# A change to a kernel

A Trainium2 kernel in raw Bass. Each change is traced through the code before it is run; then its result is given, and at the end why.

## The inputs

From the reference program:

~~~python
D_MODEL = 2048
BATCH = 1
SEQ = 256
DEPTH = 2
N_MIXERS = 2
HEAD_DIM = 64
N_HEADS = D_MODEL // HEAD_DIM
SWA_KV_HEADS = 8
SWA_GROUP = N_HEADS // SWA_KV_HEADS
WINDOW = 128
BLOCK = 128
ROPE_THETA = 500000.0
ROT_DIM = HEAD_DIM // 4
D_FF = int(math.ceil((8 * D_MODEL / 3) / 256) * 256)
N_SWA = (DEPTH + 1) // 2
N_FOX = DEPTH // 2
RMS_EPS = 1e-6
kernel_name = "hybrid_swa_sink_fox_swiglu_sandwich"
_drawn_inputs = setup_inputs
def setup_inputs(seed: int = 0) -> dict:
    key = jax.random.key(seed)
    ks = jax.random.split(key, 10)
    f32 = jnp.float32
    x = jax.random.normal(ks[0], (BATCH, SEQ, D_MODEL), f32)
    positions = jnp.broadcast_to(jnp.arange(SEQ, dtype=jnp.int32), (BATCH, SEQ)).astype(jnp.int32)
    norm_gains = 1.0 + 0.05 * jax.random.normal(ks[1], (DEPTH, 4, D_MODEL), f32)
    swa_in_dim = (N_HEADS + 2 * SWA_KV_HEADS) * HEAD_DIM
    swa_w_in = jax.random.normal(ks[2], (N_SWA, D_MODEL, swa_in_dim), f32) * D_MODEL ** -0.5
    swa_sinks = 0.5 * jax.random.normal(ks[3], (N_SWA, N_HEADS), f32)
    swa_w_out = jax.random.normal(ks[4], (N_SWA, N_HEADS * HEAD_DIM, D_MODEL), f32) * (N_HEADS * HEAD_DIM) ** -0.5
    fox_in_dim = 3 * N_HEADS * HEAD_DIM + N_HEADS
    fox_w_in = jax.random.normal(ks[5], (N_FOX, D_MODEL, fox_in_dim), f32) * D_MODEL ** -0.5
    fox_b_f = 2.0 + 0.5 * jax.random.normal(ks[6], (N_FOX, N_HEADS), f32)
    fox_w_out = jax.random.normal(ks[7], (N_FOX, N_HEADS * HEAD_DIM, D_MODEL), f32) * (N_HEADS * HEAD_DIM) ** -0.5
    ffn_w_gate_up = jax.random.normal(ks[8], (DEPTH, D_MODEL, 2 * D_FF), f32) * D_MODEL ** -0.5
    ffn_w_down = jax.random.normal(ks[9], (DEPTH, D_FF, D_MODEL), f32) * D_FF ** -0.5
    return {"x": x, "positions": positions, "norm_gains": norm_gains,
            "swa_w_in": swa_w_in, "swa_sinks": swa_sinks, "swa_w_out": swa_w_out,
            "fox_w_in": fox_w_in, "fox_b_f": fox_b_f, "fox_w_out": fox_w_out,
            "ffn_w_gate_up": ffn_w_gate_up, "ffn_w_down": ffn_w_down}
def setup_inputs(seed=0):
    import zlib
    import numpy as np
    out = dict(_drawn_inputs(seed))
    spreads = {}
    factors = {}
    for name, (base, spread) in spreads.items():
        noise = np.random.default_rng([zlib.crc32(name.encode()), seed]).standard_normal(out[name].shape)
        drawn = base * np.exp(spread * noise) if base else spread * noise
        out[name] = __import__('jax').numpy.asarray(drawn.astype(out[name].dtype))
    for name, factor in factors.items():
        out[name] = (out[name] * factor).astype(out[name].dtype)
    return out
~~~

## The kernel

This version passes the check below. Parts that the changes do not touch are left out, as marked.

~~~python
from contextlib import ExitStack
import concourse.bass as bass
import numpy as np
from concourse import mybir
from concourse.alu_op_type import AluOpType as ALU
F32 = mybir.dt.float32
F32R = mybir.dt.float32r
I32 = mybir.dt.int32
ACT = mybir.ActivationFunctionType
AX = mybir.AxisListType
P = 128
D = 2048
SEQ = 256
NT = SEQ // P
KT = D // P
CH = 512
NC_D = D // CH
DH = 64
NH = D // DH
GH = CH // DH
NG = NH // GH
# ... lines 22 to 25 left out
HALF = ROT // 2
# ... lines 27 to 31 left out
UT = 16
STEPS = NT * UT
RING = 24
STAGE = 8
PAIR = 2
NSTAGE = STAGE // PAIR
LOOP_UNITS = 3
LT = LOOP_UNITS * UT
SWA_UNITS = 2 + NG
FOX_UNITS = 3 * NG
U_SWA = 0
U_SWA_OUT = U_SWA + SWA_UNITS
U_FFN = [U_SWA_OUT + NC_D, 0]
U_FOX = U_FFN[0] + 3 * FG
# ... lines 46 to 53 stand in the diff
X_STEPS = (8, 11, 14, 18)
X_REST_STEPS = (10, 13, 16, 20)
# ... lines 56 to 62 stand in the diff
    if not last:
        return s // UT, s % UT
    if s < 24:
        return s // 12, s % 12
    return (s - 24) // 4, 12 + s % 4
def transposes_in_order():
    number = {}
    def use(*key):
        number[key] = len(number)
# ... lines 72 to 93 stand in the diff
TR = transposes_in_order()
TR_LOOP = TR[("qk", U_FOX + 6, 0)] - TR[("qk", U_FOX + 3, 0)]
def build(nc, x, positions, norm_gains, swa_w_in, swa_sinks, swa_w_out,
          fox_w_in, fox_b_f, fox_w_out, ffn_w_gate_up, ffn_w_down, out):
    with ExitStack() as ctx:
        def sb(name, shape, dt=F32):
            return ctx.enter_context(nc.sbuf_tensor(name, shape, dt))
        def sem(name):
            return ctx.enter_context(nc.semaphore(name))
        ring_hi = sb("ring_hi", [P, RING, CH], F32R)
        ring_lo = sb("ring_lo", [P, RING, CH], F32R)
        stage = sb("stage", [P, STAGE, CH])
        x_sb = sb("x_sb", [P, NT, D])
        a_hi = sb("a_hi", [P, KT, SEQ], F32R)
        a_lo = sb("a_lo", [P, KT, SEQ], F32R)
        ident = sb("ident", [P, P])
        mask = sb("mask", [P, 3, P])
# ... lines 111 to 114 left out
        sinks_p = sb("sinks_p", [P, NH])
        b_f = sb("b_f", [P, NH])
        ones = sb("ones", [P, 1])
        inv_freq = sb("inv_freq", [P, HALF])
        half_pow = sb("half_pow", [P, 1])
        pos_i = sb("pos_i", [P, NT], I32)
        pos_f = sb("pos_f", [P, NT])
        ssq = sb("ssq", [P, NT, NC_D])
        xsq = sb("xsq", [P, NT])
        post_ms = sb("post_ms", [P, NT])
        post_r = sb("post_r", [P, NT])
        pre_ms = sb("pre_ms", [P, NT])
        pre_r = sb("pre_r", [P, NT])
        carrier = sb("carrier", [P, 1])
# ... lines 129 to 136 stand in the diff
        base = arena.manual_sbuf_range[0] if arena.manual_sbuf_range else nc.lookup_mloc(arena).addr
        base = (base + 127) // 4096 * 4096 + 3968 if base % 4096 > 3968 else base // 4096 * 4096 + 3968
        def at(name, offset, shape, dt=F32):
            return nc.alloc_sbuf_tensor_at(name, shape, dt, offset=base + offset)
        o_t = at("o_t", 0, [P, KT, SEQ])
        stg = at("stg", 16 * KB, [P, NT, CH])
# ... lines 143 to 151 stand in the diff
        h_hi = at("h_hi", 0, [P, 4, SEQ], F32R)
        h_lo = at("h_lo", 4 * KB, [P, 4, SEQ], F32R)
        h_sb = at("h_sb", 8 * KB, [P, NT, CH])
        fg_raw = at("fg_raw", 0, [P, KT, NH])
        fg_hi = at("fg_hi", 2 * KB, [P, KT, NH], F32R)
        fg_lo = at("fg_lo", 4 * KB, [P, KT, NH], F32R)
        tri = at("tri", 6 * KB, [P, P])
        fz = at("fz", 7 * KB, [P, 6, NT, NH])
        cum_t = at("cum_t", 9 * KB, [NH, SEQ])
        rope_tmp = at("rope_tmp", 41 * KB, [P, GH, ROT])
        gains_in = at("gains_in", 0, [P, P])
        trig = at("trig", 1 * KB, [P, 8, NT, HALF])
        bank = [ctx.enter_context(nc.psum_tensor(f"bank{b}", [P, CH], F32)) for b in range(8)]
        main = bank[0:4]
        o_ps, tr_ps = bank[2], bank[3]
        s_ps = bank[4:6]
        xt_ps = bank[6:8]
        x_ps = [bank[b] for b in (6, 7, 4, 5)]
        x_loaded = [sem(f"x_loaded{n}") for n in range(NT * NC_D)]
        gains_loaded, pos_loaded, sinks_loaded, bf_loaded, sinks_turned = (
            sem(n) for n in ("gains_loaded", "pos_loaded", "sinks_loaded", "bf_loaded", "sinks_turned"))
        consts_made, gains_tr, gains_made, trig_step, rope_made = (sem(n) for n in ("consts_made", "gains_tr", "gains_made", "trig_step", "rope_made"))
        ident_made, rope_part = sem("ident_made"), sem("rope_part")
        raw_loaded = [sem(f"raw_loaded{k}") for k in range(NSTAGE)]
        hi_ready, lo_ready, tile_used = sem("hi_ready"), sem("lo_ready"), sem("tile_used")
        proj_done, proj_read, roped = sem("proj_done"), sem("proj_read"), sem("roped")
# ... lines 178 to 185 stand in the diff
        ht_done, ht_hi, ht_lo = sem("ht_done"), sem("ht_hi"), sem("ht_lo")
        down_done, y_added, y_squared = sem("down_done"), sem("y_added"), sem("y_squared")
        gb_loaded, post_sum, post_mean, post_rstd = sem("gb_loaded"), sem("post_sum"), sem("post_mean"), sem("post_rstd")
        y_gained, x_new = sem("y_gained"), sem("x_new")
        x_sum = sem("x_sum")
        x_squared, pre_mean, pre_rstd = sem("x_squared"), sem("pre_mean"), sem("pre_rstd")
        xt_done, xt_hi, xt_lo = sem("xt_done"), sem("xt_hi"), sem("xt_lo")
        fg_loaded, fg_hi_made, fg_lo_made, fg_done = sem("fg_loaded"), sem("fg_hi_made"), sem("fg_lo_made"), sem("fg_done")
        zt_read, z_done = sem("zt_read"), sem("z_done")
        fz_dve, fz_act, tri_made, cum_done, cum_made, cum_stored = (sem(n) for n in ("fz_dve", "fz_act", "tri_made", "cum_done", "cum_made", "cum_stored"))
        cum_loaded = [sem(f"cum_loaded{k}") for k in range(4)]
        biased, stored = sem("biased"), sem("stored")
        cum_dram = nc.dram_tensor("cum_scratch", (NH, SEQ), F32, kind="Internal").ap()
        def weights(u, i, pr):
            def cols(w, first, row=0):
# ... lines 201 to 204 left out
            if u < U_FFN[0]:
                G, half = divmod(pr, 2)
# ... lines 207 to 209 left out
            if u < U_FOX or u >= U_FFN[1]:
                layer = 0 if u < U_FOX else 1
                g, part = divmod(u - U_FFN[layer], 3)
# ... lines 213 to 218 left out
            if u < U_FOX_OUT:
                c, part = divmod(u - U_FOX, 3)
                return cols(fox_w_in[0], c * CH + (D, 2 * D, 0)[part] + i * CH)
            return cols(fox_w_out[0], CH * (u - U_FOX_OUT))
        def loads_before(pair):
            turn = pair // NSTAGE + 1
# ... lines 225 to 241 left out
        def tok(t):
            return slice(t * P, (t + 1) * P)
# ... lines 244 to 260 left out
        def ffn_part(u):
            for layer in range(2):
                if U_FFN[layer] <= u < U_FFN[layer] + 3 * FG:
                    return (layer, *divmod(u - U_FFN[layer], 3))
            return None
        def attended(u):
            if 3 <= u <= 6:
                return u - 3
# ... lines 269 to 277 stand in the diff
            return u in (0, 2, 3, 4, 5) or (U_FOX <= u < U_FOX_OUT and (u - U_FOX) % 3 != 1)
        def qk_transposed(u, s):
            if u <= 1:
                return [(0, t) for t in range(NT) if (u, s) == (1, 14 + 6 * t)]
            found = []
            if holds_qk(u) and s == (28 if u == U_FOX else 24 if attended(u) is None else STD["qk0"]):
                found.append((u, 0))
            if holds_qk(u - 1) and s == (LAST if u == U_SWA_OUT or u == U_FOX_OUT else STD)["tr"]:
# ... lines 286 to 314 left out
        def _(sp):
            def load_x(t, q):
                sp.dma_start(x_sb[:, t, col(q)], x[0, tok(t), col(q)]).then_inc(x_loaded[2 * q + t], 16)
            def unit(u, i):
                for pr in range(UT // PAIR):
                    if u == 0:
                        load_x(pr % 2, pr // 2)
                    pair = u * (UT // PAIR) + pr
                    slot = pair % NSTAGE
                    if pair >= NSTAGE:
                        sp.wait_ge(raw_loaded[slot], 16)
                        sp.wait_ge(lo_ready, PAIR * (pair - NSTAGE + 1) + LT * i)
                    to = stage[:, slot * PAIR:(slot + 1) * PAIR, :]
                    if U_SWA_OUT <= u < U_FFN[0]:
                        for a, rows in enumerate(weights(u, i, pr)):
                            sp.dma_start(to[DH * a:DH * (a + 1)], rows).then_inc(raw_loaded[slot], 16)
# ... lines 331 to 333 left out
            for t in range(NT):
                for q in range(NC_D):
                    sp.wait_ge(x_new, 8 * 3 + 4 * t + q + 1)
                    sp.dma_start(out[0, tok(t), col(q)], x_sb[:, t, col(q)]).then_inc(stored, 16)
            sp.wait_ge(stored, 16 * NT * NC_D)
        @block.scalar
        def _(act):
            act.dma_start(gains_in[:, :], norm_gains.rearrange("l g (k p) -> (l g k) p", p=P)).then_inc(gains_loaded, 16)
            def round_tile(u, i, j):
                n = u * UT + j
                pair = n // PAIR
                if j % PAIR == 0:
                    act.wait_ge(raw_loaded[pair % NSTAGE], loads_before(pair) + 16 * LT // STAGE * i)
# ... lines 347 to 350 left out
                if row is None:
                    nc.scalar.activation(ring_hi[:, n % RING, :], src, ACT.Identity).then_inc(hi_ready, 1)
# ... lines 353 to 355 left out
            def x_heads(b, t, q):
                n, ps = x_part(b, t, q)
                act.wait_ge(xt_done, n + 1)
                nc.scalar.activation(a_hi[:, 4 * q:4 * q + 4, tok(t)],
                                     ps[:, :].rearrange("p (k m) -> p k m", k=4), ACT.Identity).then_inc(xt_hi, 1)
            def x_squares(b, t):
                act.wait_ge(xt_done, x_part(b, t, NC_D - 1)[0] + 1)
                nc.scalar.activation(y_sb[:, t, :], x_sb[:, t, :], ACT.Square, accum_out=xsq[:, t:t + 1]).then_inc(x_squared, 1)
            def chunk_squares(t, q):
                nc.scalar.activation(y_sb[:, t, col(q)], x_sb[:, t, col(q)], ACT.Square,
                                     accum_out=ssq[:, t, q:q + 1]).then_inc(x_squared, 1)
            def read_projection(u, i, t):
                wait_swept(act, u, i, t)
                n = out_chunk(u)
                if n is not None:
                    nc.scalar.activation(y_sb[:, t, col(n)], main[t][:, :], ACT.Identity)
                    nc.scalar.activation(main[t][:, :], main[t][:, :], ACT.Square,
                                         accum_out=ssq[:, t, n:n + 1]).then_inc(proj_read, 1)
                    return
                act.wait_ge(pre_rstd, (0 if u < U_FOX else 4) + t + 1)
                if is_v(u):
                    if u > U_FOX + 1:
                        act.wait_ge(pv_done, 2 * (NG + (u - U_FOX) // 3) + 2 * i)
                    dst = v_sb[:, t, :]
                else:
                    before = stg_before(u, t)
                    if before is not None:
                        act.wait_ge(tr_done, before + 1 + TR_LOOP * i)
                    dst = stg[:, t, :]
                src = main[t][:, :]
                if 0 < u < U_FOX and not is_v(u):
                    dst = dst.rearrange("p (h a d) -> p a h d", a=2, d=DH)
                    src = src.rearrange("p (a h d) -> p a h d", a=2, d=DH)
                nc.scalar.activation(dst, src, ACT.Identity, scale=pre_r[:, t:t + 1]).then_inc(proj_read, 1)
# ... lines 390 to 417 stand in the diff
                    for k in range(KT):
                        nc.scalar.activation(fg_hi[:, k, :], fg_raw[:, k, :], ACT.Identity,
                                             scale=g_t[:, 4 * KT + k:4 * KT + k + 1]).then_inc(fg_hi_made, 1)
                if s == FG_STEPS["exp"]:
                    act.wait_ge(fz_dve, 2)
                    nc.scalar.activation(fz[:, 2], fz[:, 1], ACT.Exp).then_inc(fz_act, 1)
                    act.wait_ge(fz_act, 1)
                    nc.scalar.activation(fz[:, 3], fz[:, 2], ACT.Ln, bias=1.0).then_inc(fz_act, 1)
            def unit(u, i):
                ffn = ffn_part(u)
                G = attended(u)
                when = LAST if u in (U_SWA_OUT, U_FOX_OUT) else STD
                first_of_ffn = ffn and ffn[1:] == (0, 0)
                for s in range(STEPS):
# ... lines 432 to 437 left out
                    if ffn is None:
                        if u in (U_SWA_OUT, U_FOX_OUT):
                            for kp, t in LATE_O.get(s, ()):
                                o_heads(0 if u < U_FOX else 1, kp, t)
                            if s == 28:
                                read_projection(u, i, 0)
                        elif u > 0 and s == 16:
                            read_projection(u, i, 0)
# ... lines 446 to 461 stand in the diff
                        if part == 1 and s in (0, 2):
                            t = s // 2
                            wait_swept(act, u - 1, i, t)
                            act.wait_ge(pre_rstd, 2 * (2 * layer + 1) + t + 1)
# ... lines 466 to 469 left out
                        if (part, s) in ((1, 21), (2, 5)):
                            t = 0 if part == 1 else 1
                            act.wait_ge(ht_done, 2 * f + t + 1 + 2 * i)
                            nc.scalar.activation(h_hi[:, :, tok(t)], xt_ps[t][:, :].rearrange("p (k m) -> p k m", k=4),
                                                 ACT.Identity).then_inc(ht_hi, 1)
# ... lines 475 to 492 left out
            def squares_of_y(b, t, n):
                f = (b // 2) * FG - 1
                act.wait_ge(y_added, 8 * f + 4 * t + n + 1)
                nc.scalar.activation(main[n][:, :], y_sb[:, t, col(n)], ACT.Square,
                                     accum_out=ssq[:, t, n:n + 1]).then_inc(y_squared, 1)
# ... lines 498 to 512 left out
        def _(dve):
            def rest_tile(u, i, j):
# ... lines 515 to 517 left out
                src, hi, lo = stage[:, n % STAGE, :], ring_hi[:, n % RING, :].bitcast(F32), ring_lo[:, n % RING, :]
                if row is None:
                    nc.vector.tensor_tensor(lo, src, hi, ALU.subtract).then_inc(lo_ready, 1)
                else:
                    nc.vector.scalar_tensor_tensor(out=lo, in0=src, scalar=g_t[:, row * KT + j:row * KT + j + 1], in1=hi,
                                                   op0=ALU.mult, op1=ALU.subtract).then_inc(lo_ready, 1)
            def x_rests(b, t, q):
                n, ps = x_part(b, t, q)
                dve.wait_ge(xt_hi, n + 1)
                hi = a_hi[:, 4 * q:4 * q + 4, tok(t)].bitcast(F32)
                nc.vector.tensor_tensor(a_lo[:, 4 * q:4 * q + 4, tok(t)], ps[:, :].rearrange("p (k m) -> p k m", k=4),
                                        hi, ALU.subtract).then_inc(xt_lo, 1)
            def x_mean(b, t):
                if b == 0:
                    dve.wait_ge(x_squared, NT * NC_D)
                    nc.vector.tensor_reduce(xsq[:, t:t + 1], ssq[:, t, :], AX.X, ALU.add).then_inc(x_sum, 1)
# ... lines 534 to 536 left out
                nc.vector.tensor_scalar(pre_ms[:, t:t + 1], xsq[:, t:t + 1], 1.0 / D, EPS, ALU.mult, ALU.add).then_inc(pre_mean, 1)
            def y_mean(b, t):
# ... lines 539 to 542 left out
                nc.vector.tensor_reduce(post_ms[:, t:t + 1], ssq[:, t, :], AX.X, ALU.add).then_inc(post_sum, 1)
                dve.wait_ge(post_sum, 2 * (b - 1) + t + 1)
                nc.vector.tensor_scalar(post_ms[:, t:t + 1], post_ms[:, t:t + 1], 1.0 / D, EPS, ALU.mult, ALU.add).then_inc(post_mean, 1)
            def y_gain(b, t, q):
# ... lines 547 to 551 left out
                nc.vector.tensor_tensor(y_sb[:, t, col(q)], y_sb[:, t, col(q)], g_b[:, col(q)], ALU.mult).then_inc(y_gained, 1)
            def residual_sum(b, t, q):
# ... lines 554 to 556 left out
                nc.vector.scalar_tensor_tensor(out=x_sb[:, t, col(q)], in0=y_sb[:, t, col(q)], scalar=post_r[:, t:t + 1],
                                               in1=x_sb[:, t, col(q)], op0=ALU.mult, op1=ALU.add).then_inc(x_new, 1)
            def read_transposed(u, i, t):
                n = TR[("qk", u, t)]
                dve.wait_ge(tr_done, n + 1 + TR_LOOP * i)
# ... lines 562 to 573 stand in the diff
                b = (2 * m + a) % 4
                j = head_slot(G, m, a)
                if G < NG:
                    if G > 0 or m >= 2:
                        dve.wait_ge(pt_done, n - 3 if m >= 2 else GH * G)
                    init = sinks[:, GH * G + 4 * a + m:GH * G + 4 * a + m + 1]
                    add = mask[:, :, :].rearrange("p a b -> p (a b)")
                else:
# ... lines 582 to 618 stand in the diff
                    for k in range(KT):
                        dve.wait_ge(fg_hi_made, k + 1)
                        nc.vector.scalar_tensor_tensor(out=fg_lo[:, k, :], in0=fg_raw[:, k, :],
                                                       scalar=g_t[:, 4 * KT + k:4 * KT + k + 1], in1=fg_hi[:, k, :].bitcast(F32),
                                                       op0=ALU.mult, op1=ALU.subtract).then_inc(fg_lo_made, 1)
                if s == FG_STEPS["copy"]:
                    dve.wait_ge(fg_done, 1)
                    nc.vector.tensor_copy(cum_t[:, :], s_ps[0][0:NH, 0:SEQ]).then_inc(zt_read, 1)
                if s == FG_STEPS["z"]:
# ... lines 628 to 635 left out
                    nc.vector.scalar_tensor_tensor(out=fz[:, 1], in0=fz[:, 0], scalar=-1.0, in1=fz[:, 0],
                                                   op0=ALU.mult, op1=ALU.min).then_inc(fz_dve, 1)
# ... lines 638 to 641 left out
            def read_cumulated():
                dve.wait_ge(cum_done, 1)
                dve.wait_ge(z_done, 1)
                nc.vector.tensor_scalar(cum_t[:, :], s_ps[0][0:NH, 0:SEQ], -1.0 / SCALE, None, ALU.mult).then_inc(cum_made, 1)
            def unit(u, i):
                ffn = ffn_part(u)
                G = attended(u)
                when = LAST if u in (U_SWA_OUT, U_FOX_OUT) else STD
                for s in range(STEPS):
# ... lines 651 to 677 left out
                    if ffn is None:
# ... lines 679 to 682 left out
                        if u in (U_SWA_OUT, U_FOX_OUT):
                            layer = 0 if u < U_FOX else 1
                            for kp, t in LATE_O.get(s, ()):
                                o_rests(layer, kp, t)
                        if U_FOX <= u <= U_FOX + 1:
                            forget_gate(s + STEPS * (u - U_FOX))
# ... lines 689 to 710 stand in the diff
                        if (part, s) in ((1, 17), (2, 1)):
                            t = 0 if part == 1 else 1
                            dve.wait_ge(gate_read, 2 * f + t + 1 + 2 * i)
                            wait_swept(dve, u if part == 1 else u - 1, i, t)
                            nc.vector.scalar_tensor_tensor(out=h_sb[:, t, :], in0=main[2 + t][:, :], scalar=pre_r[:, t:t + 1],
                                                           in1=h_sb[:, t, :], op0=ALU.mult, op1=ALU.mult).then_inc(hidden, 1)
                        if (part, s) in ((1, 22), (2, 6)):
                            t = 0 if part == 1 else 1
                            dve.wait_ge(ht_hi, 2 * f + t + 1 + 2 * i)
                            nc.vector.tensor_tensor(h_lo[:, :, tok(t)], xt_ps[t][:, :].rearrange("p (k m) -> p k m", k=4),
                                                    h_hi[:, :, tok(t)].bitcast(F32), ALU.subtract).then_inc(ht_lo, 1)
# ... lines 722 to 728 left out
            def add_y(u, f, i, g, k):
                t, n = divmod(k, NC_D)
                wait_swept(dve, u, i, t, n)
                dst = y_sb[:, t, col(n)]
                if g == 0:
                    nc.vector.tensor_copy(dst, main[n][:, :]).then_inc(y_added, 1)
                else:
                    dve.wait_ge(y_added, 8 * (f - 1) + k + 1 + 8 * i)
                    nc.vector.tensor_tensor(dst, main[n][:, :], dst, ALU.add).then_inc(y_added, 1)
# ... lines 738 to 768 left out
            nc.vector.tensor_copy(g_t[:, :], tr_ps[:, 0:P]).then_inc(gains_made, 1)
# ... lines 770 to 778 left out
            for h in range(2):
                part = slice(h * HALF, (h + 1) * HALF)
# ... lines 781 to 786 left out
            nc.vector.tensor_copy(sinks_p[:, :].rearrange("p (g m a) -> p g m a", g=NG, a=2),
                                  sinks[:, :].rearrange("p (g a m) -> p g m a", g=NG, a=2)).then_inc(sinks_turned, 1)
# ... lines 789 to 795 left out
        def _(pool):
            nc.gpsimd.memset(ident[:, :], 0.0).then_inc(ident_made, 1)
# ... lines 798 to 817 left out
            def rstd(src, dst, t, meaned, count, done):
                pool.wait_ge(meaned, count)
                nc.gpsimd.tensor_tensor(dst[:, t:t + 1], src[:, t:t + 1], half_pow[:, :], ALU.pow).then_inc(done, 1)
            def post(b, t):
                rstd(post_ms, post_r, t, post_mean, 2 * (b - 1) + t + 1, post_rstd)
            def rope(u, t):
# ... lines 824 to 829 left out
                c = rope_c[:, t, :].unsqueeze(1).to_broadcast([P, GH, ROT])
                s1 = rope_s[:, t, 0:HALF].unsqueeze(1).to_broadcast([P, GH, HALF])
                s2 = rope_s[:, t, HALF:ROT].unsqueeze(1).to_broadcast([P, GH, HALF])
                nc.gpsimd.tensor_tensor(tmp[:, :, 0:HALF], v[:, :, HALF:ROT], s1, ALU.mult)
                nc.gpsimd.tensor_tensor(tmp[:, :, HALF:ROT], v[:, :, 0:HALF], s2, ALU.mult).then_inc(rope_part, 1)
                n = 2 * (2 * r + t)
                pool.wait_ge(rope_part, n + 1)
# ... lines 837 to 850 stand in the diff
            def bias(c, i, j):
                n = GH * c + j
                pool.wait_ge(cum_loaded[j % 4], 16 * (GH // 4 * c + j // 4 + 1) + 16 * (GH // 4) * i)
# ... lines 854 to 871 stand in the diff
            for t in range(NT):
                rstd(pre_ms, pre_r, t, pre_mean, t + 1, pre_rstd)
# ... lines 874 to 885 stand in the diff
                load_gains(2 * layer + 1)
                for b in (2 * layer + 1, 2 * layer + 2):
                    post(b, 0)
# ... lines 889 to 898 left out
                if layer == 0:
# ... lines 900 to 906 left out
                    pool.wait_ge(y_gained, 16)
                    with pool.Fori(0, NG) as c:
                        for j in range(4):
# ... lines 910 to 917 stand in the diff
            def product(dst, hi_a, lo_a, hi_w, lo_w, start, stop):
                nc.tensor.matmul(dst, hi_a, hi_w, start=start, stop=False)
                nc.tensor.matmul(dst, hi_a, lo_w, start=False, stop=False)
                return nc.tensor.matmul(dst, lo_a, hi_w, start=False, stop=stop)
# ... lines 922 to 932 left out
            def free_tr(n, i):
                if n >= 1:
                    pe.wait_ge(tr_read, n + TR_LOOP * i)
            def transpose_qk(u, i, t):
                if u < U_FOX:
                    pe.wait_ge(roped, 2 * max(u - 1, 0) + t + 1)
                else:
                    pe.wait_ge(proj_read, 2 * mixer_unit(u) + t + 1 + 6 * i)
                free_tr(TR[("qk", u, t)], i)
# ... lines 942 to 954 stand in the diff
                if m == 0:
                    pe.wait_ge(tr_read, TR[("qk", qk_unit(G), 1)] + 1 + TR_LOOP * i)
                if n >= 2:
                    pe.wait_ge(row_maxed, n + GH * i)
                b = G if G < NG else m
                for lo, hi, keys in ((0, P, P), (P, SEQ, SEQ)):
                    for a in range(2):
                        rows = slice(DH * a, DH * (a + 1))
                        last = nc.tensor.matmul(s_ps[a][:, lo:lo + keys], q_t[rows, m, lo:hi], k_t[rows, b, 0:keys], start=True, stop=True)
                        if lo:
                            last.then_inc(scored, 1)
# ... lines 966 to 981 stand in the diff
                            pe.wait_ge(pt_read, n + a + 1 + GH * i)
                        v0 = DH * (2 * G + a) if G < NG else DH * (2 * m + a)
                        dst = o_ps[DH * a:DH * (a + 1), SEQ * (m % 2) + P * part:SEQ * (m % 2 + 1)]
                        last = nc.tensor.matmul(dst, v_sb[:, part, v0:v0 + DH], prob_t[:, a, lo:hi], start=part == 0, stop=part == 1)
                if m % 2:
                    last.then_inc(pv_done, 1)
            def qk_unit(G):
                return 2 + G if G < NG else U_FOX + 3 * (G - NG) + 2
# ... lines 990 to 1005 left out
            def cumulate():
                pe.wait_ge(fz_dve, 3)
                pe.wait_ge(tri_made, 2)
                dst = s_ps[0]
                nc.tensor.matmul(dst[0:NH, 0:P], fz[:, 4, 0, :], tri[:, :], start=True, stop=True)
                nc.tensor.matmul(dst[0:NH, P:SEQ], fz[:, 4, 0, :], ones[:, :].to_broadcast([P, P]), start=True, stop=False)
                nc.tensor.matmul(dst[0:NH, P:SEQ], fz[:, 4, 1, :], tri[:, :], start=False, stop=True).then_inc(cum_done, 1)
            def input_block(u, s, t, j, last_order):
# ... lines 1014 to 1016 left out
                if last_order and j % 2 == 0:
                    pe.wait_ge(ot_lo[t], 8 * (0 if u < U_FOX else 1) + j // 2 + 1)
            def accumulator(u, i, t, j):
# ... lines 1020 to 1029 left out
                layer, g, part = ffn
                f = layer * FG + g
                if part < 2:
                    n = 2 * part + t
                    if j == 0:
                        if g > 0:
                            pe.wait_ge(y_added, 8 * (f - 1) + 4 + n + 1 + 8 * i)
                        elif part == 0:
                            pe.wait_ge(proj_read, 2 * mixer_unit(U_FFN[layer] - 1) + t + 1)
# ... lines 1039 to 1048 left out
            def unit(u, i):
# ... lines 1050 to 1052 left out
                when = LAST if last_order else STD
                down = ffn is not None and ffn[2] == 2
                for s in range(STEPS):
# ... lines 1056 to 1062 left out
                    dst = accumulator(u, i, t, j)
                    a_h, a_l, k = (h_hi, h_lo, j % 4) if down else (a_hi, a_lo, j)
                    n_k = 4 if down else KT
                    last = product(dst[:, :], a_h[:, k, tok(t)], a_l[:, k, tok(t)], ring_hi[:, n % RING, :], ring_lo[:, n % RING, :],
# ... lines 1067 to 1069 left out
                    elif k == n_k - 1:
                        if ffn is None:
                            done = proj_done
                        else:
# ... lines 1074 to 1092 stand in the diff
                        if s + STEPS * (u - U_FOX) == FG_STEPS["gate"]:
                            forget_gate()
                        if s + STEPS * (u - U_FOX) == FG_STEPS["turn"]:
                            transpose_gates()
# ... lines 1097 to 1112 left out
            nc.tensor.transpose(tr_ps[:, 0:P], gains_in[:, :], ident[:, :]).then_inc(gains_tr, 1)
# ... lines 1114 to 1127 left out
~~~

## The check

Each version is built for the chip and then run in the instruction-level simulator with its race detector on. The run must end, and the outputs must be finite and agree with the reference within bounds. A version can fail by a data race, a semaphore race, a deadlock, NaN or inf, wrong values, a read of memory that it has not written, or a refusal by the build. The simulator fills memory that was never written with NaN and refuses most reads of bytes that still belong to an earlier tile.

## Change 1, to the kernel above

~~~diff
--- before.py
+++ after.py
@@ -46,8 +46,8 @@
 U_FOX_OUT = U_FOX + FOX_UNITS
 U_FFN[1] = U_FOX_OUT + NC_D
 U_END = U_FFN[1] + 3 * FG
-STD = dict(tr=4, first=6, every=4, o0=18, qk0=21, o1=26)
-LAST = dict(tr=2, first=3, every=3, o0=12, o1=18)
+STD = dict(tr=4, first=6, every=4, norm=4, turn=6, pv=8, qk0=21)
+LAST = dict(tr=4, first=6, every=3, norm=3, turn=5, pv=7)
 HP = GH // 2
 X0_STEPS = (22, 24, 26, 28)
 X0_REST_STEPS = (24, 26, 28, 30)
@@ -56,7 +56,7 @@
 FG_STEPS = dict(split=34, gate=42, copy=44, turn=46, z=48, exp=50, log=52, cumulate=56, read=57)
 EARLY_O = {20 + 2 * kp: kp for kp in range(5)}
 LATE_O = {0: [(5, 0), (0, 1)], 2: [(1, 1)], 4: [(2, 1)], 6: [(3, 1)], 8: [(4, 1)], 10: [(5, 1)],
-          20: [(6, 0), (6, 1)], 24: [(7, 0), (7, 1)]}
+          16: [(6, 0), (6, 1)], 22: [(7, 0), (7, 1)]}
 def step_order(s, first=False, last=False):
     if first:
         return s // 4 % 2, s // 8 * 4 + s % 4
@@ -72,22 +72,14 @@
     for u in range(SWA_UNITS + 1):
         if u in (1, 3, 4, 5, 6):
             use("qk", {1: 0}.get(u, u - 1), 1)
-        if u >= 3:
-            use("o", u - 3, 0)
         if u in (0, 2, 3, 4, 5):
             use("qk", u, 0)
-        if u >= 3:
-            use("o", u - 3, 1)
     for c in range(NG + 1):
         u = U_FOX + 3 * c
         if c > 0:
             use("qk", u - 1, 1)
-            use("o", NG + c - 1, 0)
         if c < NG:
             use("qk", u, 0)
-        if c > 0:
-            use("o", NG + c - 1, 1)
-        if c < NG:
             use("qk", u, 1)
             use("qk", u + 2, 0)
     return number
@@ -129,8 +121,6 @@
         row_mx = sb("row_mx", [P, GH, NT])
         neg_mx = sb("neg_mx", [P, GH, NT])
         den = sb("den", [P, GH, NT])
-        sink_e = sb("sink_e", [P, GH, NT])
-        den_all = sb("den_all", [P, GH, NT])
         rden = sb("rden", [P, GH, NT])
         KB = 1024
         arena = sb("arena", [P, 51 * 1024 // 4])
@@ -143,9 +133,8 @@
         v_sb = at("v_sb", 20 * KB, [P, NT, CH])
         k_t = at("k_t", 24 * KB, [P, GH // 2, SEQ])
         q_t = at("q_t", 28 * KB, [P, GH // 2, SEQ])
-        prob = at("prob", 32 * KB, [P, 4, 3 * P])
-        prob_t = at("prob_t", 38 * KB, [P, 2, 3 * P])
-        rden_w = at("rden_w", 45 * KB, [P, NT, CH // 2])
+        prob = at("prob", 32 * KB, [P, 4, 3 * P + NT])
+        prob_t = at("prob_t", 45 * KB, [P, 2, 3 * P])
         cum_b = at("cum_b", 41 * KB, [P, 4, SEQ])
         y_sb = at("y_sb", 16 * KB, [P, NT, D])
         g_b = at("g_b", 32 * KB, [P, D])
@@ -178,8 +167,7 @@
         tr_done, tr_read = sem("tr_done"), sem("tr_read")
         scored, row_maxed, maxed, exped = sem("scored"), sem("row_maxed"), sem("maxed"), sem("exped")
         pt_done, pt_read, pv_done = sem("pt_done"), sem("pt_read"), sem("pv_done")
-        sink_diff, sink_exp, den_added, den_inverted = (sem(n) for n in ("sink_diff", "sink_exp", "den_added", "den_inverted"))
-        divided, den_wide = sem("divided"), sem("den_wide")
+        sink_set, den_inverted, normed, o_read = (sem(n) for n in ("sink_set", "den_inverted", "normed", "o_read"))
         ot_hi = [sem(f"ot_hi{t}") for t in range(NT)]
         ot_lo = [sem(f"ot_lo{t}") for t in range(NT)]
         gate_done, gate_read, up_done, hidden = sem("gate_done"), sem("gate_read"), sem("up_done"), sem("hidden")
@@ -269,9 +257,18 @@
             if U_FOX + 3 <= u <= U_FOX_OUT and (u - U_FOX) % 3 == 0:
                 return NG + (u - U_FOX) // 3 - 1
             return None
-        def pair_step(when, s, k):
-            m, rest = divmod(s - when["first"], when["every"])
-            return m - k if rest == 0 and 0 <= m - k < HP else None
+        def pair_step(when, s, stage=None):
+            m, rest = divmod(s - when["first"] - (when[stage] if stage else 0), when["every"])
+            return m if rest == 0 and 0 <= m < HP else None
+        def columns(t, sink=False):
+            first = t * (P + 1)
+            return slice(first, first + (t + 1) * P + sink)
+        def outputs_read(G, half):
+            return 2 * (G - G // NG) + half
+        def head_outputs(kp, t):
+            if kp // 2 == NG - 1:
+                return o_ps[:, :].rearrange("p (k m) -> p k m", k=2)[:, :, tok(t)]
+            return o_t[:, 2 * kp:2 * kp + 2, tok(t)]
         def head_slot(G, m, a):
             return 2 * m + a
         def holds_qk(u):
@@ -390,28 +387,33 @@
             def exponentials(G, i, m, a):
                 n = GH * G + 2 * m + a
                 act.wait_ge(maxed, n + 1 + GH * i)
+                sink = G < NG
+                if sink:
+                    act.wait_ge(sink_set, HP * G + m + 1)
                 b = (2 * m + a) % 4
                 j = head_slot(G, m, a)
-                nc.scalar.activation(prob[:, b, 0:P], prob[:, b, 0:P], ACT.Exp, bias=neg_mx[:, j, 0:1],
-                                     accum_out=den[:, j, 0:1])
-                nc.scalar.activation(prob[:, b, P:3 * P], prob[:, b, P:3 * P], ACT.Exp, bias=neg_mx[:, j, 1:2],
-                                     accum_out=den[:, j, 1:2]).then_inc(exped, 1)
-            def sink_terms(G, g4):
-                if G < NG:
-                    act.wait_ge(sink_diff, 2 * G + g4 + 1)
-                    nc.scalar.activation(sink_e[:, 4 * g4:4 * g4 + 4, :], sink_e[:, 4 * g4:4 * g4 + 4, :],
-                                         ACT.Exp).then_inc(sink_exp, 1)
-            def read_spread(G, i, g4):
-                act.wait_ge(tr_done, TR[("o", G, g4)] + 1 + TR_LOOP * i)
+                for t in range(NT):
+                    cols = columns(t, sink)
+                    last = nc.scalar.activation(prob[:, b, cols], prob[:, b, cols], ACT.Exp, bias=neg_mx[:, j, t:t + 1],
+                                                accum_out=den[:, j, t:t + 1])
+                last.then_inc(exped, 1)
+            def read_probabilities(G, i, m):
+                for a in range(2):
+                    act.wait_ge(pt_done, GH * G + 2 * m + a + 1 + GH * i)
+                    nc.scalar.activation(prob_t[:, a, :], xt_ps[a][:, 0:3 * P], ACT.Identity).then_inc(pt_read, 1)
+            def read_output(G, i, g4):
+                act.wait_ge(pv_done, 2 * G + g4 + 1 + 2 * i)
                 first = 4 * (G % NG) + 2 * g4 + 4 * i
-                nc.scalar.activation(o_t[:, bass.ds(first, 2), :], tr_ps[:, :].rearrange("p (k m) -> p k m", k=2),
-                                     ACT.Identity).then_inc(tr_read, 1)
+                nc.scalar.activation(o_t[:, bass.ds(first, 2), :], o_ps[:, :].rearrange("p (k m) -> p k m", k=2),
+                                     ACT.Identity).then_inc(o_read, 1)
             def o_heads(layer, kp, t):
                 G, g4 = divmod(kp, 2)
-                act.wait_ge(divided, 2 * (NG * layer + G) + g4 + 1)
+                if G == NG - 1:
+                    act.wait_ge(pv_done, 2 * (NG * layer + G) + g4 + 1)
+                else:
+                    act.wait_ge(o_read, outputs_read(NG * layer + G, g4) + 1)
                 wait_swept(act, (U_SWA_OUT, U_FOX_OUT)[layer] - 1, 0, t)
-                nc.scalar.activation(a_hi[:, 2 * kp:2 * kp + 2, tok(t)], o_t[:, 2 * kp:2 * kp + 2, tok(t)],
-                                     ACT.Identity).then_inc(ot_hi[t], 1)
+                nc.scalar.activation(a_hi[:, 2 * kp:2 * kp + 2, tok(t)], head_outputs(kp, t), ACT.Identity).then_inc(ot_hi[t], 1)
             def forget_gate(s):
                 if s == FG_STEPS["split"]:
                     act.wait_ge(fg_loaded, 16)
@@ -446,16 +448,18 @@
                         if U_FOX <= u <= U_FOX + 1:
                             forget_gate(s + STEPS * (u - U_FOX))
                     if G is not None:
-                        m = pair_step(when, s, 0)
+                        m = pair_step(when, s, "turn")
+                        if m is not None:
+                            read_probabilities(G, i, m)
+                        m = pair_step(when, s)
                         if m is not None:
                             exponentials(G, i, m, 0)
-                        if s in (when["o0"], when["o1"]):
-                            read_spread(G, i, (when["o0"], when["o1"]).index(s))
-                        m = pair_step(when, s - 1, 0)
+                        m = pair_step(when, s, "pv")
+                        if m in (1, 3) and (G + 1) % NG:
+                            read_output(G, i, m // 2)
+                        m = pair_step(when, s - 1)
                         if m is not None:
                             exponentials(G, i, m, 1)
-                            if m % 2:
-                                sink_terms(G, m // 2)
                     if ffn:
                         layer, g, part = ffn
                         f = layer * FG + g
@@ -562,12 +566,6 @@
                 is_k = u in (0, U_FOX) or (u > U_FOX and (u - U_FOX) % 3 == 0)
                 dst = k_t if is_k else q_t
                 nc.vector.tensor_copy(dst[:, :, tok(t)], tr_ps[:, :].rearrange("p (k m) -> p k m", k=GH // 2)).then_inc(tr_read, 1)
-            def divide_output(G, i, g4):
-                dve.wait_ge(tr_read, TR[("o", G, g4)] + 1 + TR_LOOP * i)
-                dve.wait_ge(pv_done, 2 * G + g4 + 1 + 2 * i)
-                first = 4 * (G % NG) + 2 * g4 + 4 * i
-                o = o_t[:, bass.ds(first, 2), :]
-                nc.vector.tensor_tensor(o, o_ps[:, :].rearrange("p (k m) -> p k m", k=2), o, ALU.mult).then_inc(divided, 1)
             def masked_max(G, i, m, a):
                 n = GH * G + 2 * m + a
                 dve.wait_ge(scored, n + 1 + GH * i)
@@ -582,37 +580,29 @@
                     dve.wait_ge(biased, n - GH * NG + 1 + GH * i)
                     nc.vector.memset(carrier[:, :], 0.0)
                     init = LOWEST
-                    add = prob[:, b, :]
+                    add = None
                 for t, (lo, hi) in enumerate(((0, P), (P, 3 * P))):
-                    last = nc.vector.tensor_tensor_reduce(out=prob[:, b, lo:hi], in0=s_ps[a][:, lo:hi], in1=add[:, lo:hi],
+                    dst = prob[:, b, columns(t)]
+                    last = nc.vector.tensor_tensor_reduce(out=dst, in0=s_ps[a][:, lo:hi], in1=dst if add is None else add[:, lo:hi],
                                                           scale=SCALE, scalar=init, op0=ALU.add, op1=ALU.max,
                                                           accum_out=row_mx[:, j, t:t + 1])
                 last.then_inc(row_maxed, 1)
                 dve.wait_ge(row_maxed, n + 1 + GH * i)
                 nc.vector.tensor_scalar(neg_mx[:, j, :], row_mx[:, j, :], -1.0, None, ALU.mult).then_inc(maxed, 1)
-            def read_probabilities(G, i, m, a):
-                dve.wait_ge(pt_done, GH * G + 2 * m + a + 1 + GH * i)
-                nc.vector.tensor_copy(prob_t[:, a, :], xt_ps[a][:, 0:3 * P]).then_inc(pt_read, 1)
-            def sink_difference(G, g4):
-                if G < NG:
-                    h = GH * G + 4 * g4
-                    dve.wait_ge(maxed, h + 4)
-                    nc.vector.tensor_tensor(sink_e[:, 4 * g4:4 * g4 + 4, :], neg_mx[:, 4 * g4:4 * g4 + 4, :],
-                                            sinks_p[:, h:h + 4].unsqueeze(2).to_broadcast([P, 4, NT]), ALU.add).then_inc(sink_diff, 1)
-            def denominators(G, i, g4):
-                n = 2 * G + g4
-                part = slice(4 * g4, 4 * g4 + 4)
-                dve.wait_ge(exped, GH * G + 4 * g4 + 4 + GH * i)
-                if G < NG:
-                    dve.wait_ge(sink_exp, n + 1)
-                    nc.vector.tensor_tensor(den_all[:, part, :], den[:, part, :], sink_e[:, part, :], ALU.add).then_inc(den_added, 1)
-                    dve.wait_ge(den_added, n + 1)
-                    nc.vector.reciprocal(rden[:, part, :], den_all[:, part, :]).then_inc(den_inverted, 1)
-                else:
-                    nc.vector.reciprocal(rden[:, part, :], den[:, part, :]).then_inc(den_inverted, 1)
+            def normalise(G, i, m):
+                dve.wait_ge(exped, GH * G + 2 * m + 2 + GH * i)
+                pair = slice(2 * m, 2 * m + 2)
+                nc.vector.reciprocal(rden[:, pair, :], den[:, pair, :]).then_inc(den_inverted, 1)
+                dve.wait_ge(den_inverted, HP * G + m + 1 + HP * i)
+                for a in range(2):
+                    p = prob[:, (2 * m + a) % 4, :]
+                    j = head_slot(G, m, a)
+                    for t in range(NT):
+                        last = nc.vector.tensor_scalar(p[:, columns(t)], p[:, columns(t)], rden[:, j, t:t + 1], None, ALU.mult)
+                    last.then_inc(normed, 1)
             def o_rests(layer, kp, t):
                 dve.wait_ge(ot_hi[t], 8 * layer + kp + 1)
-                nc.vector.tensor_tensor(a_lo[:, 2 * kp:2 * kp + 2, tok(t)], o_t[:, 2 * kp:2 * kp + 2, tok(t)],
+                nc.vector.tensor_tensor(a_lo[:, 2 * kp:2 * kp + 2, tok(t)], head_outputs(kp, t),
                                         a_hi[:, 2 * kp:2 * kp + 2, tok(t)].bitcast(F32), ALU.subtract).then_inc(ot_lo[t], 1)
             def forget_gate(s):
                 if s == FG_STEPS["split"]:
@@ -689,22 +679,13 @@
                         if s + STEPS * (u - U_FOX) == FG_STEPS["read"]:
                             read_cumulated()
                     if G is not None:
-                        m = pair_step(when, s, 0)
+                        m = pair_step(when, s, "norm")
+                        if m is not None:
+                            normalise(G, i, m)
+                        m = pair_step(when, s)
                         if m is not None:
                             masked_max(G, i, m, 0)
                             masked_max(G, i, m, 1)
-                            if m % 2:
-                                sink_difference(G, m // 2)
-                        m = pair_step(when, s, 1)
-                        if m is not None:
-                            read_probabilities(G, i, m, 0)
-                            read_probabilities(G, i, m, 1)
-                        m = pair_step(when, s, 2)
-                        if m in (0, 2):
-                            denominators(G, i, m // 2)
-                        m = pair_step(when, s - 1, 2)
-                        if m in (1, 3):
-                            divide_output(G, i, m // 2)
                     if ffn:
                         layer, g, part = ffn
                         f = layer * FG + g
@@ -837,14 +818,13 @@
                 nc.gpsimd.tensor_tensor(v[:, :, 0:ROT], v[:, :, 0:ROT], c, ALU.mult).then_inc(rope_part, 1)
                 pool.wait_ge(rope_part, n + 2)
                 nc.gpsimd.tensor_tensor(v[:, :, 0:ROT], v[:, :, 0:ROT], tmp[:, :, :], ALU.add).then_inc(roped, 1)
-            def widen(G, i, g4):
-                n = 2 * G + g4
-                pool.wait_ge(den_inverted, n + 1 + 2 * i)
-                if n > 0:
-                    pool.wait_ge(tr_done, TR[("o", G, 0) if g4 else ("o", G - 1, 1)] + 1 + TR_LOOP * i)
-                of_heads = rden[:, 4 * g4:4 * g4 + 4, :].rearrange("p j t -> p t j").unsqueeze(3).to_broadcast([P, NT, 4, DH])
-                nc.gpsimd.tensor_tensor(rden_w[:, :, :].rearrange("p t (j d) -> p t j d", d=DH), of_heads,
-                                        ones[:, 0:1].unsqueeze(2).unsqueeze(3).to_broadcast([P, NT, 4, DH]), ALU.mult).then_inc(den_wide, 1)
+            def set_sinks(G, m):
+                h = GH * G + 2 * m
+                if h >= 4:
+                    pool.wait_ge(exped, h - 2)
+                b = 2 * m % 4
+                nc.gpsimd.tensor_copy(prob[:, b:b + 2, P:3 * P + NT:2 * P + 1],
+                                      sinks_p[:, h:h + 2].unsqueeze(2).to_broadcast([P, 2, NT])).then_inc(sink_set, 1)
             def load_cum(c, i, j):
                 pool.dma_start(cum_b[:, j % 4, :], cum_dram[bass.ds(GH * c + j + GH * i, 1), :].to_broadcast([P, SEQ])).then_inc(
                     cum_loaded[j % 4], 16)
@@ -854,18 +834,13 @@
                 pool.wait_ge(pt_done, GH * NG + (n - 3 if j >= 4 else GH * c) + GH * i)
                 cb = cum_b[:, j % 4, :]
                 pb = prob[:, j % 4, :]
-                nc.gpsimd.tensor_tensor(pb[:, 0:P], cb[:, 0:P], mask[:, 0, :], ALU.add)
-                nc.gpsimd.tensor_copy(pb[:, P:2 * P], cb[:, 0:P])
-                nc.gpsimd.tensor_tensor(pb[:, 2 * P:3 * P], cb[:, P:SEQ], mask[:, 2, :], ALU.add).then_inc(biased, 1)
+                later = pb[:, columns(1)]
+                nc.gpsimd.tensor_tensor(pb[:, columns(0)], cb[:, 0:P], mask[:, 0, :], ALU.add)
+                nc.gpsimd.tensor_copy(later[:, 0:P], cb[:, 0:P])
+                nc.gpsimd.tensor_tensor(later[:, P:SEQ], cb[:, P:SEQ], mask[:, 2, :], ALU.add).then_inc(biased, 1)
                 if j + 4 < GH:
                     pool.wait_ge(biased, n + 1 + GH * i)
                     load_cum(c, i, j + 4)
-            def widen_looped(c, g4):
-                pool.wait_ge(den_inverted, 2 * NG + g4 + 1 + 2 * c)
-                pool.wait_ge(tr_done, TR[("o", NG, 0)] + 1 + TR_LOOP * c if g4 else TR[("qk", U_FOX + 2, 0)] + 1 + TR_LOOP * c)
-                of_heads = rden[:, 4 * g4:4 * g4 + 4, :].rearrange("p j t -> p t j").unsqueeze(3).to_broadcast([P, NT, 4, DH])
-                nc.gpsimd.tensor_tensor(rden_w[:, :, :].rearrange("p t (j d) -> p t j d", d=DH), of_heads,
-                                        ones[:, 0:1].unsqueeze(2).unsqueeze(3).to_broadcast([P, NT, 4, DH]), ALU.mult).then_inc(den_wide, 1)
             def load_gains(b):
                 layer, which = divmod(b - 1, 2)
                 pool.dma_start(g_b[:, :], norm_gains[layer, 2 * which + 1, :].partition_broadcast(P)).then_inc(gb_loaded, 16)
@@ -874,12 +849,13 @@
             pool.wait_ge(rope_made, 2)
             for u in (0, 2, 3, 4, 5, 6):
                 if u >= 3:
-                    widen(u - 3, 0, 0)
+                    set_sinks(u - 3, 2)
+                    set_sinks(u - 3, 3)
                 if u < 6:
                     rope(u, 0)
-                if u >= 3:
-                    widen(u - 3, 0, 1)
-                if u < 6:
+                    if u >= 2:
+                        set_sinks(u - 2, 0)
+                        set_sinks(u - 2, 1)
                     rope(u, 1)
             for layer in range(2):
                 pool.wait_ge(pv_done, 2 * NG * (layer + 1))
@@ -910,8 +886,6 @@
                             load_cum(0, c, j)
                         for j in range(GH):
                             bias(0, c, j)
-                        for g4 in range(2):
-                            widen_looped(c, g4)
                         pool.wait_ge(biased, GH * c + GH)
         @block.tensor
         def _(pe):
@@ -942,13 +916,6 @@
                 src = stg[:, t, :]
                 for k in range(GH // 2):
                     last = nc.tensor.transpose(tr_ps[:, k * P:(k + 1) * P], src[:, k * P:(k + 1) * P], ident[:, :])
-                last.then_inc(tr_done, 1)
-            def spread_denominators(G, i, g4):
-                pe.wait_ge(den_wide, 2 * G + g4 + 1 + 2 * i)
-                free_tr(TR[("o", G, g4)], i)
-                for k in range(2):
-                    for t in range(NT):
-                        last = nc.tensor.transpose(tr_ps[:, (2 * k + t) * P:(2 * k + t + 1) * P], rden_w[:, t, k * P:(k + 1) * P], ident[:, :])
                 last.then_inc(tr_done, 1)
             def scores(G, i, m):
                 n = GH * G + 2 * m
@@ -966,16 +933,19 @@
             def transpose_p(G, i, m):
                 for a in range(2):
                     n = GH * G + 2 * m + a
-                    pe.wait_ge(exped, n + 1 + GH * i)
+                    pe.wait_ge(normed, n + 1 + GH * i)
                     if n >= 2:
                         pe.wait_ge(pt_read, n - 1 + GH * i)
                     for k in range(3):
-                        last = nc.tensor.transpose(xt_ps[a][:, k * P:(k + 1) * P], prob[:, (2 * m + a) % 4, k * P:(k + 1) * P], ident[:, :])
+                        last = nc.tensor.transpose(xt_ps[a][:, k * P:(k + 1) * P], prob[:, (2 * m + a) % 4, k * P + (k > 0):][:, 0:P], ident[:, :])
                     last.then_inc(pt_done, 1)
             def times_v(G, i, m):
                 n = GH * G + 2 * m
-                if m % 2 == 0 and n > 0:
-                    pe.wait_ge(divided, n // 4 + 2 * i)
+                if m == 2 and (G + 1) % NG == 0:
+                    for t in range(NT):
+                        pe.wait_ge(ot_lo[t], 8 * (G // NG) + 7)
+                elif m % 2 == 0 and n > 0:
+                    pe.wait_ge(o_read, outputs_read(G, m // 2) + 2 * i)
                 for part, (lo, hi) in enumerate(((0, 2 * P), (2 * P, 3 * P))):
                     for a in range(2):
                         if part == 0:
@@ -1074,19 +1044,15 @@
                             done = (gate_done, up_done, down_done)[ffn[2]]
                         last.then_inc(done, 1)
                     if G is not None:
-                        m = pair_step(when, s, 0)
+                        m = pair_step(when, s)
                         if m is not None:
                             scores(G, i, m)
-                        m = pair_step(when, s, 2)
+                        m = pair_step(when, s, "pv")
                         if m is not None:
                             times_v(G, i, m)
-                        m = pair_step(when, s, 1)
+                        m = pair_step(when, s, "turn")
                         if m is not None:
                             transpose_p(G, i, m)
-                        if s == when["o0"]:
-                            spread_denominators(G, i, 0)
-                        if s == when["o1"]:
-                            spread_denominators(G, i, 1)
                     if ffn is None:
                         for v, t in qk_transposed(u, s):
                             transpose_qk(v, i, t)
~~~

### Trace

1. Hunks in order.
- STD/LAST: the steps become norm, turn and pv offsets, and LAST now has tr=4, first=6.
- LATE_O: kp 6 and 7 move to steps 16 and 22.
- TR loses the "o" entries.
- sink_e, den_all and rden_w are removed. prob widens to [P,4,386] at 32 KB. prob_t moves to 45 KB.
- New semaphores: sink_set, normed, o_read.
- New helpers: pair_step by stage, columns, outputs_read, head_outputs.
- ACT: exponentials include a sink column, prob_t is copied from xt_ps, read_output copies o_ps to o_t, and o_heads reads o_ps for the last group.
- DVE: masked_max writes shifted columns, normalise is new, and o_rests reads head_outputs.
- POOL: set_sinks replaces widen, and bias uses shifted columns.
- PE: transpose_p waits on normed, times_v waits on o_read or ot_lo, and spread_denominators is removed.

2. Layout. GH=8, NG=4, HP=4.
- prob takes 4·386·4 = 6176 bytes, from 32768 to 38944, below cum_b at 41984.
- prob_t takes 3072 bytes, from 46080 to 49152. cum_b ends at 41984+4096 = 46080.
- base lies at most 3968 bytes into the arena (up to 4095 on the other branch), so the end is at most 53247 against an arena of 52224. The old rden_w ended at 48128.
- The arena address and the allocator's bound are not printed, so this stays open. An overrun depends on the offset exceeding 3072.

3. Columns.
- columns(0) is 0:128, or 0:129 with the sink. columns(1) is 129:385, or 129:386.
- set_sinks writes `P:3*P+NT:2*P+1`, which is 128 and 385. These are exactly the two sink columns.
- transpose_p starts at 0, 129 and 257, so it skips both sink columns.
- den includes exp(sink − max) through accum_out. sinks_p is ordered (g m a), so h=8G+2m+a matches.

4. Schedule. STD: scores at 6, 10, 14, 18; normalise at 10..22; turn at 12..24; pv at 14..26. LAST: scores at 6, 9, 12, 15; normalise at 9..18; turn at 11, 14, 17, 20; pv at 13, 16, 19, 22. All are below 32.

5. Can set_sinks overwrite a sink column that is still in use? For h=4 (G=0, m=2, b=0,1), `pool.wait_ge(exped, h - 2)` is exped≥2, meaning heads 0 and 1 have finished exp. Only exp touches the sink column, since normalise uses columns(t) without the sink. For G=1, m=0, h=8 gives exped≥6, which covers heads 4 and 5 in slots 0 and 1. ACT waits on `sink_set, HP*G+m+1`, and POOL's order is (0,0),(0,1),(0,2),(0,3),(1,0)…, so the counts agree.

6. Is the first read of sinks_p ordered? set_sinks(0,0) has no wait of its own. It follows `pool.wait_ge(rope_made, 2)` and rope(2,0). The sinks_p copy increments sinks_turned, and the wait on that semaphore is in omitted lines 789–795 or 798–817. The removed reader was on DVE, so that wait may be DVE's.
- POOL chain: rope(2,0) needs the projection of unit 2, which needs `lo_ready` from DVE tiles issued after the preamble copy.
- If DVE waits on sinks_turned before its units, the chain orders POOL's read. POOL's earlier `rstd` also waits on pre_mean from DVE.
- The line with that wait is left out.

7. Does POOL's order deadlock? At u=3, POOL runs set_sinks(0,2) (exped≥2), then (0,3) (exped≥4), then rope(3,0), then set_sinks(1,0) (exped≥6) and (1,1) (exped≥8), then rope(3,1).
- exped 4 comes at ACT step 11, and ACT reads the t=0 projection at step 16.
- exped 8 comes at step 19 and needs sink_set 4, which is already given.
- PE's transpose_qk(3,0) at step 21 needs rope(3,0), which is available.
- No cycle forms.

8. Reuse of prob slots.
- masked_max at m=2 waits on `pt_done, n-3`. For n=4 that is 1, the transpose of head 0, and normed precedes it.
- The FOX bias waits on pt_done in the same way.
- normalise of m runs on DVE before masked_max of m+1, on the other slot pair. It waits on exped≥2m+2, which ACT issues one step after its first exp.
- The reciprocal to tensor_scalar read is guarded by `den_inverted`, at one increment per pair: HP·G+m+1+HP·i.
- den[j] is rewritten by the next group's exp only after maxed, which follows DVE's den_inverted wait.
- Closed.

9. prob_t, now written by ACT. Writing pair m+1 must follow times_v(m)'s reads. pt_done for m+1 comes from PE transposes. In STD, times_v(m) is at 14+4m and transpose_p(m+1) is at 16+4m. In LAST they are at 13+3m and 14+3m. The Trainium skill page on TensorE states that matmuls complete in program order, so pt_done covers those reads. xt_ps reuse is held by `pt_read, n-1`.

10. o_read counts. There are two reads per group, skipped for G=3 and G=7.
- times_v(0,2) waits on 1, and (1,0) waits on 2. (3,0) waits on 6.
- (4,0) waits on outputs_read=6, which is already met. o_ps was last read by o_rests in U_SWA_OUT, and a whole FFN using main[2] lies between.
- (4,2) waits on 7, and (7,0) waits on 12.
- o_heads for kp=5 waits on outputs_read(2,1)+1 = 6, which is correct.
- In the loop, a G=7 reached as G+i would evaluate `(G+1)%NG` wrongly. G=7 is u=U_FOX_OUT, which uses LAST and lies outside the loop.

11. Last group, read straight from bank 2.
- times_v(3,1) at PE step 16 gives pv_done=7. ACT at step 16 runs o_heads(6,0) and (6,1) after pv_done≥7. DVE at step 16 runs o_rests(6,0) after ot_hi[0]≥7, then o_rests(6,1) after ot_hi[1]≥7.
- Both engines now read o_ps over all 128 partitions.
- ACT's read for (6,0) completes and ot_hi[0] becomes 7. ACT at once starts its read for (6,1) of bank 2. DVE, released by ot_hi[0], reads bank 2 for (6,0).
- Does anything order them? ACT's waits for (6,1) are pv_done, already met, and wait_swept on unit u−1, which concerns PE. DVE's wait is only `ot_hi[t], 8*layer+kp+1`.
- Nothing separates the two reads. The Trainium skill page on PSUM states that ScalarE-read with VectorE-read on one bank × quadrant raises PSUM_COLLISION, even at disjoint columns, and that readers get wrong data.
- Before the change both read SBUF o_t. The same overlap recurs for kp=7 at step 22 and in layer 1.

12. Remaining waits.
- times_v(3,2) at step 19 waits on ot_lo[t]≥7 for both t, so PE's write is ordered after those reads.
- After kp=7, main[2] is next written by the FFN. input_block has already waited on ot_lo for j//2=7.
- In step_order(last), j 12–15 start at s=24, after step 22. No deadlock.
- tr_read and tr_done lose the "o" entries consistently.

13. Weighing. The counts, columns and PE ordering close. The arena end and the sinks_p order rest on omitted lines. The printed lines show one unordered pair: ACT's o_heads(·,6,1) and DVE's o_rests(·,6,0) reading PSUM bank 2 with no semaphore between them, on every schedule. The forecast is a PSUM bank conflict in U_SWA_OUT. A pass would require that read against read on one bank is not flagged.

Verdict before the run: it fails with a data race (chance of passing: 42 in 100).

### Result

The version failed with a data race.

~~~text
PsumBankConflict: PSUM bank conflict (core 0): DVE READ(bank2) and the earlier Activation READ(bank2) both use PSUM bank 2, partitions 0-31, and nothing orders them: the earlier instruction is Activation instruction #261 and engine DVE is only synchronized with Activation instructions through #260.
Prior Instruction I-2166 : ACT Activation wait:S[tile_used]>=96 out=[dt.float32r@a_hi_set+3200:[[4096, 128], [256, 2], [1, 128]]] in=[dt.float32@bank2_set+128:[[512, 128], [256, 2], [1, 128]], 0, 1, 0] func=ActivationFunctionType.Identity  update:S[ot_hi1]++1
Current Instruction I-5072 : DVE TensorTensor wait:S[ot_hi0]>=7 out=[dt.float32r@a_lo_set+3072:[[4096, 128], [256, 2], [1, 128]]] in=[dt.float32@bank2_set:[[512, 128], [256, 2], [1, 128]], dt.float32@a_hi_set+3072:[[4096, 128], [256, 2], [1, 128]]] op=AluOpType.subtract  update:S[ot_lo0]++1
~~~

## Trying a fix

Step 11 already found this. The message's ACT I-2166 is `o_heads(0, 6, 1)` (`bank2_set+128`, increments ot_hi1), and DVE I-5072 is `o_rests(0, 6, 0)`, held only by ot_hi0 >= 7. A repair must complete DVE's t=0 read before ACT's t=1 read, for kp 6 and 7 in both layers.

~~~diff
--- before.py
+++ after.py
@@ -411,4 +411,6 @@
                 if G == NG - 1:
                     act.wait_ge(pv_done, 2 * (NG * layer + G) + g4 + 1)
+                    if t == 1:
+                        act.wait_ge(ot_lo[0], 8 * layer + kp + 1)
                 else:
                     act.wait_ge(o_read, outputs_read(NG * layer + G, g4) + 1)
~~~

The bank 2 reads now alternate: ACT t=0, DVE t=0, ACT t=1, DVE t=1. `times_v` at m=2 waits for both ot_lo counts before kp 7's outputs are written, which orders the pairs. DVE handles t=0 before t=1 and needs only ot_hi[0] there, so no cycle is visible. The count is kp + 1 per layer. The left-out tile order and the FOX layer, probably not yet reached by the run, remain risks; a pass is likelier than not. Chance of passing: 76 in 100.

The patched version passed the check.

The run confirms that the check passes with the added ACT wait and no deadlock; on a chip it was not run. The patch cures the fault for kp 6 and 7 in both layers and gives up the overlap of ACT's t=1 read with DVE's t=0 read. "A repair must complete DVE's t=0 read before ACT's t=1 read" is too strong: holding DVE until `ot_hi[1]` would also order them. That the new wait closes no cycle rested on left-out lines, namely the order of the tiles around these calls on ACT and DVE; the passing run settles it for the simulator only.

## Why change 1 failed

The deciding rule comes from the Trainium skill, "PSUM — Partial Sum Buffer": two engines on one bank × quadrant collide, read against read and at disjoint columns included. Before the change both engines read SBUF `o_t` here, so no PSUM bank was shared and the `ot_hi` wait for the same columns was enough.

A chip would be harmed where the two reads overlap: status 1004 and mostly wrong read data, according to that page (not run).

The trace in hindsight. Step 11 decided it, and it holds.

Step 2's "at most 53247" was recounted (49152 + 4095). Up to a remainder of 3968, `base` moves by 3968 less the remainder. From 3969 on, `(base + 127) // 4096` rounds up, giving 8064 − remainder, at most 4095. The stated bound therefore holds.

Steps 2 (arena end), 6 (`sinks_turned`) and 10 (FFN between uses of bank 2) rested on left-out lines. The patched version keeps all three unchanged, which settles them for the simulator only. Step 13's doubt is settled: read against read is flagged.

To carry over. When a change moves the source of a two-engine hi/lo split from SBUF to a PSUM bank, check that a semaphore orders every read of that bank × quadrant by one engine against the other engine's neighbouring reads, not only against the read for the same columns.
